# A change to a kernel

A Trainium2 kernel in raw Bass. Each change is traced through the code before it is run; then its result is given, and at the end why.

## The inputs

From the reference program:

~~~python
D_MODEL = 1024
BATCH = 1
SEQ = 256
DEPTH = 2
HEAD_DIM = 64
N_Q_HEADS = 8
N_KV_HEADS = 2
GQA_GROUP = N_Q_HEADS // N_KV_HEADS
ATTN_WIDTH = N_Q_HEADS * HEAD_DIM
KV_WIDTH = N_KV_HEADS * HEAD_DIM
QKV_COLS = ATTN_WIDTH + 2 * KV_WIDTH
CONV_WIDTH = D_MODEL - ATTN_WIDTH
IN_COLS = QKV_COLS + 3 * CONV_WIDTH
D_FF = 2752
BLOCK = 128
WINDOW = 128
N_BUCKETS = 32
MAX_DISTANCE = 128
GRID_W = 64
ROPE_THETA = 10000.0
SHORT_K = 3
HYENA_EMB = 33
HYENA_FILTER_WIDTH = 64
HYENA_MIN_DECAY = math.log(1e-2) / 0.3
HYENA_MAX_DECAY = math.log(1e-2) / 1.5
EPS = 1e-6
NEG_INF = -1e30
N_EVEN = (DEPTH + 1) // 2
N_ODD = DEPTH // 2
DEPTH_2 = 1
MEM_LEN = 256
LRU_WIDTH = 512
LRU_BLOCKS = 8
LRU_BLOCK = LRU_WIDTH // LRU_BLOCKS
CONV_WIDTH_2 = 4
LRU_C = 8.0
MLA_HEADS = 8
QK_NOPE = 64
QK_ROPE = 32
QK_HEAD = QK_NOPE + QK_ROPE
V_DIM = 64
Q_LORA = 256
KV_LORA = 128
MLA_WIDTH = MLA_HEADS * V_DIM
Q_BLOCK = 128
MIX_WIDTH = LRU_WIDTH + MLA_WIDTH
OFF_Y = LRU_WIDTH
MEM_HEADS = 4
def setup_inputs(seed=0):
    out = dict(first_inputs(seed))
    for name, value in second_inputs(seed + 1).items():
        if name != "x":
            out[name + "_2"] = value
    return out
def setup_inputs(seed=0):
    import zlib
    import numpy as np
    out = dict(_drawn_inputs(seed))
    spreads = {}
    factors = {'rel_table': 3.23,
     'norm_g': 3.282,
     'a_qk_g': 8.0,
     'a_sink': 8.0,
     'b_conv_b': 7.248,
     'c_qk_g': 8.0,
     'd_conv_b': 4.168,
     'd_f_b1': 4.389,
     'd_f_b2': 4.673,
     'd_f_b3': 3.906,
     'd_f_freq': 7.364,
     'lru_b_a_2': 64.0,
     'lru_b_i_2': 64.0,
     'q_a_norm_2': 2.679,
     'mla_q_norm_2': 3.827,
     'mla_k_norm_2': 2.885,
     'mem_attn_norm_2': 8.0,
     'mem_norm_2': 8.0,
     'mem_q_norm_2': 8.0,
     'mem_k_norm_2': 8.0,
     'ffn_conv_b_2': 64.0,
     'lru_conv_b_2': 3.65,
     'lru_out_norm_2': 4.334,
     'mla_out_norm_2': 4.944,
     'ffn_norm_2': 8.0}
    for name, (base, spread) in spreads.items():
        noise = np.random.default_rng([zlib.crc32(name.encode()), seed]).standard_normal(out[name].shape)
        drawn = base * np.exp(spread * noise) if base else spread * noise
        out[name] = __import__('jax').numpy.asarray(drawn.astype(out[name].dtype))
    for name, factor in factors.items():
        out[name] = (out[name] * factor).astype(out[name].dtype)
    return out
~~~

## The kernel

This version passes the check below. Parts that the changes do not touch are left out, as marked.

~~~python
import math
import numpy as np
import concourse.bass as bass
from concourse import mybir
ACT = mybir.ActivationFunctionType
ALU = mybir.AluOpType
AXX = mybir.AxisListType.X
F32 = mybir.dt.float32
F32R = mybir.dt.float32r
I32 = mybir.dt.int32
P = 128
S = 256
D = 1024
KD = D // P
# ... lines 15 to 18 left out
MOD_COLS = ITEM // KD
# ... lines 20 to 22 left out
HEAD_MODS = 6
# ... lines 24 to 33 left out
    at, out = 0, {}
# ... lines 35 to 38 left out
PARAM, N_PARAM = columns([
    ("c", 8), ("b_mod", 144), ("norm_g", 48), ("a_qg", 1), ("a_kg", 1), ("c_qg", 1), ("c_kg", 1),
# ... lines 41 to 45 left out
    ("eps", 1), ("inv", 1), ("halfpi", 1)])
CONST, N_CONST = columns([
    ("ones", P), ("ident", P), ("ind2", 8 * 16), ("ind1", 8 * 16), ("indt", 8 * P), ("swap", P), ("swap96", P), ("krsel", P),
    ("cf", 2 * S), ("sf", 2 * S), ("ci", 2 * S), ("si", 2 * S), ("cos", S), ("sin", S)])
# ... lines 50 to 64 stand in the diff
    units = []
    def ffn(f):
        for c in range(NFF + 1):
            names = [("w1", f, c), ("w3", f, c)] if c < NFF else []
            names += [("w2", f, c - 1)] if c > 0 else []
            items.append((("ffn", f, c), UNIT * len(names)))
            units.extend((n, ("ffn", f, c), UNIT * k) for k, n in enumerate(names))
            if c in MODS_OF.get(f, {}):
                items.append((("mod", MODS_OF[f][c]), ITEM))
    def proj(name, n):
        for k in range(0, n, 3):
            items.append(((name, k // 3), min(3, n - k) * UNIT))
            if name == "win0" and k + 3 in WIN_MODS:
                items.append((("mod", WIN_MODS[k + 3]), ITEM))
# ... lines 79 to 85 left out
    items.append((("lru", 0), 2048))
    items.append((("mla", 0), 2 * 768 + 768 + 512))
# ... lines 88 to 91 left out
ITEMS, UNITS = stream_plan()
# ... lines 93 to 109 left out
    def mark(self, family, *key, n=1):
        self.now[family] = self.now.get(family, 0) + n
        assert (family, key) not in self.found, (family, key)
        self.found[family, key] = self.now[family]
        return self.sem(family), n
    def at(self, family, *key):
        if self.known is not None:
            return self.sem(family), self.known[family, key]
        return self.sem(family), 1
def build(nc, stream, param_d, const_d, bias_d, filter_d, x_d, mem_d, pos_d, out_d, known):
    sig = Signals(nc, known)
    mark, at = sig.mark, sig.at
# ... lines 122 to 131 left out
    SQ = chunks("SQ", KD)
# ... lines 133 to 137 left out
    knorm, cond = sb("knorm", 8), sb("cond", 8)
    acc_mod = sb("acc_mod", 2 * MOD_COLS)[:, :].rearrange("p (a n) -> p a n", a=2)
    modv = sb("modv", 144)
# ... lines 141 to 144 left out
    pr = att[:, 0:1024].rearrange("p (a q k) -> p a q k", a=2, q=2)
    pt = att[:, 1024:2048].rearrange("p (a k q) -> p a k q", a=2, k=2)
    V = att[:, 2048:3072].rearrange("p (t n) -> p t n", t=2)
# ... lines 148 to 154 stand in the diff
    mod_slots = [scr[:, 0:ITEM], scr[:, ITEM:2 * ITEM], pr_flat[:, 0:ITEM], att[:, :]]
    rel = scr[:, ITEM:2 * ITEM].rearrange("p (h m) -> p h m", m=384)
    sc = scr[:, 0:1024].rearrange("p (a q k) -> p a q k", a=2, q=2)
# ... lines 158 to 164 left out
    def prm(name, i=0, n=1, rows=P):
        a = PARAM[name][0] + i
        return par[0:rows, a:a + n]
# ... lines 168 to 176 left out
    ones = cst("ones")
    ident = cst("ident")
    def slot(name):
        i = PLACE[name] % RING
        return ring[:, i * ITEM:i * ITEM + COLS[name]]
    def landed(name):
        if name[0] == "mod":
            k = MOD_SLOT[name[1]]
            return sig.sem(f"mod_landed{k}"), 16 * sum(MOD_SLOT[i] == k for i in range(name[1] + 1))
# ... lines 186 to 192 stand in the diff
        if name[0] in ("lru", "mla"):
            return [("lru_product", 1, 1, 3) if name[0] == "lru" else ("v_product", 1)]
        last = {}
        for u, (_, item, _) in enumerate(UNITS):
# ... lines 197 to 199 left out
    def unit_used(u):
        name = UNITS[u][0]
        if name[0] in ("w1", "w3", "w2"):
            if name[0] == "w2" and name[2] == NFF - 1:
                return "ffn_out", name[1], KD - 1
            return {"w1": "w1_used", "w3": "ffn_up", "w2": "ffn_down"}[name[0]], *name[1:]
# ... lines 206 to 210 left out
    def raw(u):
        _, item, col = UNITS[u]
        return slot(item)[:, col:col + UNIT]
# ... lines 214 to 228 left out
    NORMS = {}
# ... lines 230 to 247 left out
    HEADS = {
# ... lines 249 to 255 left out
    ROPES = {"c": (cst("cos"), cst("sin"), cst("swap"), P), "mq": (mrope[0:96, 0, :], mrope[0:96, 1, :], cst("swap96", 0, 96, 96), 96),
# ... lines 257 to 293 left out
    sq_f = SQ.rearrange("p c t -> p (c t)").rearrange("p (a t c) -> p a t c", a=2, t=2)
# ... lines 295 to 303 left out
    def scaled(k, c):
        return ("normed" if "out" in NORMS[k] else "scaled"), k, c
# ... lines 306 to 309 left out
    with nc.Block() as block:
        @block.sync
        def _(sp):
            sp.dma_start(par[:, :], param_d).then_inc(*mark("par_in", n=16))
            sp.dma_start(con[:, 0:2 * P], const_d[:, 0:2 * P]).then_inc(*mark("ones_in", n=16))
            for name, n in ITEMS:
                if name[0] == "mod":
                    i = name[1]
                    k = MOD_SLOT[i]
                    for p in [p for p in range(i) if MOD_SLOT[p] == k][-1:]:
                        sp.wait_ge(*at(*mod_read(p)))
                    if i == MODS_OF[1][0]:
                        sp.wait_ge(*at("low_att", "a", 3))
                        sp.wait_ge(*at("low_conv", 0, 3))
                    sp.dma_start(mod_slots[k], stream[ITEM_AT[name], :, 0:n]).then_inc(sig.sem(f"mod_landed{k}"), 16)
                else:
                    i = PLACE[name]
                    if i >= RING:
                        for w in item_read(WEIGHTS[i - RING]):
                            sp.wait_ge(*at(*w))
                    sp.dma_start(slot(name), stream[ITEM_AT[name], :, 0:n])\
                        .then_inc(sig.sem(f"slot_landed{i % RING}"), 16)
                if name == ("ffn", 0, 0):
                    sp.dma_start(con[:, 2 * P:N_CONST], const_d[:, 2 * P:N_CONST]).then_inc(*mark("con_in", n=16))
                if name == ("mod", 1):
                    sp.dma_start(X, x_d).then_inc(*mark("x_in", n=16))
                if name == ("ffn", 0, 1):
                    sp.dma_start(mix_flat[0:32, 0:N_BIAS], bias_d).then_inc(*mark("bias_in", n=16))
                    sp.dma_start(posi, pos_d.partition_broadcast(P)).then_inc(*mark("pos_in", n=16))
                if name == ("ffn", 0, 12):
                    sp.wait_ge(*at("line_ready"))
# ... lines 341 to 347 stand in the diff
                if name == ("ffn", 2, 1):
                    sp.wait_ge(*at("mod_acc", MODS_OF[2][0] - 1))
                    sp.dma_start(scr[:, 0:N_FILTER], filter_d).then_inc(*mark("filter_in", n=16))
                if name == ("wout2", 0):
                    sp.wait_ge(*at("lru_out", 3))
                    sp.dma_start(memt, mem_d).then_inc(*mark("mem_in", n=16))
            for m in range(KD):
                sp.wait_ge(*at("x_added", "ffn4", m))
                sp.dma_start(out_d[:, m, :], X[:, m, :]).then_inc(*mark("out_stored", m, n=16))
            sp.wait_ge(*at("out_stored", KD - 1))
        @block.tensor
        def _(pe):
            reader = {}
            def take(b, *who):
                if b in reader:
# ... lines 363 to 402 stand in the diff
                def up(c):
                    b = bank[4 + c % 2]
                    take(4 + c % 2, *(("g32", f, c) if f < 4 else ("up_padded", c)))
                    if c == 0:
                        return first_up(b)
                    for a, u in enumerate(up_units(f, c)):
# ... lines 409 to 417 left out
                def first_up(b):
                    units = list(enumerate(up_units(f, 0)))
                    for a, u in units:
                        o = b[:, a * S:(a + 1) * S]
                        for which, w in ((WH, ("high", u)), (WL, low_of(u))):
                            pe.wait_ge(*at(*w))
                            for k in range(KD):
                                if which is WH and a == 0:
                                    pe.wait_ge(*at("norm_high", key, k))
                                pe.matmul(o, part(which, u, k), XH[:, k, :], start=(which is WH and a == 0 and k == 0),
                                          stop=False, skip_group_check=True)
# ... lines 429 to 435 left out
                def down(c):
# ... lines 437 to 441 left out
                    if c == NFF - 1:
                        pe.wait_ge(*at(*low_of(u)))
                        for m in range(KD):
                            for w, x in ((WH, GH), (WH, GL), (WL, GH)):
                                last = pe.matmul(out(m), part(w, u, m), x[:, c % 2, :], start=False, stop=(w is WL),
                                                 skip_group_check=True)
                            last.then_inc(*mark("ffn_out", f, m))
                        return
                    for m in range(KD):
                        if c == 0 and m % 2 == 0:
                            take(m // 2, "x_added", f"ffn{f}", m + 1)
                        pe.matmul(out(m), part(WH, u, m), GH[:, c % 2, :], start=(c == 0 and m % 2 == 0), stop=False,
                                  skip_group_check=True)
                        pe.matmul(out(m), part(WH, u, m), GL[:, c % 2, :], start=False, stop=False, skip_group_check=True)
                    pe.wait_ge(*at(*low_of(u)))
                    for m in range(KD):
                        last = pe.matmul(out(m), part(WL, u, m), GH[:, c % 2, :], start=False, stop=False,
                                         skip_group_check=True)
                    last.then_inc(*mark("ffn_down", f, c))
                for c in range(NFF + 1):
# ... lines 462 to 465 left out
                    if c - 2 in mods:
                        mod_sum(mods[c - 2])
                    if f == 0 and c == 8:
                        pe.wait_ge(*at("bias_in"))
                        take(6, "line_ready")
# ... lines 471 to 474 left out
            def filter_step(c):
                if c in (2, 4, 6):
                    i = c // 2 - 1
                    take(6, "net_arg", i)
# ... lines 479 to 482 left out
                if 8 <= c < 12:
                    a, t = (c - 8) // 2, c % 2
                    take(6 + t, "decayed", a, t)
# ... lines 486 to 498 stand in the diff
                    take(6 + f, "spectrum", a, f)
                    pe.wait_ge(*at("even_odd"))
# ... lines 501 to 504 left out
            def proj(name, high, low, between=lambda j: None):
                q = PROJ[name]
                kc, per = q["kc"], q["per"]
                def passes(j, parts):
# ... lines 509 to 511 left out
                    for p in parts:
                        w, x = {"hh": (WH, XH), "hl": (WH, XL), "lh": (WL, XH)}[p]
                        if p == "hh":
                            take(b, *copied(name, j))
# ... lines 516 to 518 left out
                        for t in (range(2) if tokens else (0,)):
                            for k in range(kc):
# ... lines 521 to 525 left out
                                last = pe.matmul(o, lhs, rhs, start=first, stop=(p == parts[-1] and k == kc - 1),
                                                 skip_group_check=True)
# ... lines 528 to 535 left out
            def head_sum(k):
                N = HEADS[k]
# ... lines 538 to 544 left out
            def head_spread(k):
                N = HEADS[k]
# ... lines 547 to 563 left out
            def attention(a, waits):
                A = ATT[a]
# ... lines 566 to 578 left out
                for h in range(n):
                    take(6 + h % 2, "turned", a, h)
                    pe.wait_ge(*at("probs", a, h))
                    for t in range(2):
                        for u in range(2):
                            last = pe.transpose(bank[6 + h % 2][:, u * S + t * P:u * S + (t + 1) * P],
                                                pr[:, h % 2, t, u * P:(u + 1) * P], ident)
# ... lines 586 to 590 left out
                    if h % per == 0:
                        take(b, *att_read(a, h // per))
# ... lines 593 to 595 left out
                                         start=(u == 0), stop=(u == 1))
                    last.then_inc(*mark("attended", a, h))
            pe.wait_ge(*at("ones_in"))
# ... lines 599 to 607 stand in the diff
                    norm(("sub", 1, 0))
# ... lines 609 to 615 stand in the diff
                    attention("a", [("head_normed", "a", 5)])
                else:
                    head_sum("c")
                    for t in range(2):
                        take(4 + t, "z_copied", t)
                        if t == 0:
                            pe.wait_ge(*at("z_ready"))
                        for c in range(4):
                            last = pe.transpose(bank[4 + t][:, c * P:(c + 1) * P], X1[:, c, t * P:(t + 1) * P], ident)
# ... lines 625 to 627 left out
                    for f in range(2):
                        for a2 in range(2):
                            take(2 * f + a2, "spectra_mult", f)
# ... lines 631 to 635 left out
                    for c in range(4):
                        take(c, "convolved", c)
# ... lines 638 to 687 left out
            norm("lru")
            norm("mla")
            proj("wout2", *[lambda k, f=f: (f, "lru", k) if k < 4 else (f, "mla", k - 4) for f in ("norm_high", "norm_low")])
            norm("mem")
            proj("wmk", *norm_parts("mem"))
            for i in range(4):
                u = UNIT_AT["wmv", i]
                for which, x, what in ((WH, XH, "high"), (WH, XL, None), (WL, XH, "low")):
                    if what:
                        pe.wait_ge(*(at("high", u) if what == "high" else at(*low_of(u))))
                    for t in range(2):
                        if i == 0 and what == "high":
                            take(4 + t, "mv_copied", t)
                        for k in range(2):
                            kk = 2 * i + k
                            last = pe.matmul(bank[4 + t], x[:, kk, t * P:(t + 1) * P], part(which, u, k, 512),
                                             start=(kk == 0 and what == "high"), stop=(kk == 7 and what == "low"),
                                             skip_group_check=True)
                last.then_inc(*mark("mv_used", i))
            head_norm("memk")
            norm("memx")
            proj("wmq", *norm_parts("memx"))
            head_norm("memq")
            attention("e", [("head_normed", "memq", 3), ("mv_copied", 1)])
            proj("wmo", lambda k: ("mixed", "e", k), lambda k: ("low_att", "e", k))
            norm("ffn2")
# ... lines 714 to 719 stand in the diff
                    u = cursor[0]
                    act.wait_ge(*landed(UNITS[u][1]))
                    if u >= PARTS:
# ... lines 723 to 725 left out
            def load_table(func):
                act.activation(small[:, 24:25], prm("eps"), func).then_inc(*mark("table", cursor[1]))
                act.wait_ge(*at("table", cursor[1]))
                cursor[1] += 1
            def squares(k, waits):
                N = NORMS[k]
                for w in sq_read[-1:]:
                    act.wait_ge(*at(*w))
                sq_read.append(("stat_sum", k) if "out" in N else ("norm_low", k, N["n"] - 1))
                for c in range(N["n"]):
                    for w in waits(c):
                        act.wait_ge(*at(*w))
                    act.activation(SQ[:, c, :], N["src"][:, c, :], ACT.Square).then_inc(*mark("squared", k, c))
            def norm(k, waits):
                load_table(ACT.Sqrt)
                squares(k, waits)
# ... lines 742 to 748 stand in the diff
                for c in range(N["n"]):
                    act.wait_ge(*at("scaled", k, c))
                    o = XH[:, N["at"] + c, :]
                    if N["shift"] is None:
                        ins = act.activation(o, SQ[:, c, :], ACT.Copy)
                    else:
                        ins = act.activation(o, SQ[:, c, :], ACT.Identity, bias=N["shift"][:, c:c + 1])
                    ins.then_inc(*mark("norm_high", k, c))
            def added(stage):
                return lambda c: [("x_added", stage, c)]
            def ffn(f):
                split_to(up_units(f, 0)[1])
                for c in range(NFF):
# ... lines 762 to 780 left out
                    if c > 0:
                        split_to(UNIT_AT["w2", f, c - 1] + PARTS)
            def start_step(c):
                if c == 12:
                    act.wait_ge(*at("pos_reduced"))
                    act.activation(mrope[:, 1, :], mrope[:, 1, :], ACT.Sin).then_inc(*mark("mrope", 0))
                    act.activation(mrope[:, 0, :], mrope[:, 0, :], ACT.Sin, scale=-1.0, bias=prm("halfpi"))\
                        .then_inc(*mark("mrope", 1))
                if c == 14:
                    act.wait_ge(*at("lam_abs"))
                    act.activation(rates[:, 0:8], rates[:, 32:40], ACT.Exp, scale=-1.0).then_inc(*mark("lam_exp"))
            def filter_step(c):
# ... lines 793 to 796 left out
                if c in (12, 13):
# ... lines 798 to 800 left out
                    act.wait_ge(*at("decayed", a, 1))
                    ins = act.activation(sq_f[:, a], h_dec[:, a], ACT.Square)
# ... lines 803 to 809 stand in the diff
                    a, f = (c - 17) // 2, (c - 17) % 2
                    act.wait_ge(*at("spectrum_sum", a, f))
                    act.activation(KF[:, a, f, :], bank[6 + f], ACT.Copy).then_inc(*mark("spectrum", a, f))
            def copies(name, dst, ahead=PARTS, between=lambda j: None):
# ... lines 814 to 816 left out
                for j in range(n):
# ... lines 818 to 821 left out
                    between(j)
# ... lines 823 to 827 left out
            def head_squares(k, waits):
                N = HEADS[k]
                for w in waits + sq_read[-1:]:
                    act.wait_ge(*at(*w))
                sq_read.append(("head_sum", k))
                for j, s in enumerate(N["src"]):
                    last = act.activation(SQ[0:N["rows"], j, :], s, ACT.Square)
                last.then_inc(*mark("head_squared", k))
            def head_root(k):
# ... lines 837 to 839 left out
                act.activation(hstd[o:o + 16, :], bank[6][o:o + 16, 0:S], ACT.Sqrt, bias=par[o:o + 16, a:a + 1],
                               scale=1.0 / HEADS[k]["width"]).then_inc(*mark("head_root", k))
            def attention(a):
                A = ATT[a]
                n = len(A["heads"])
                def exps(h):
# ... lines 846 to 848 left out
                    if A["sink"]:
                        act.activation(small[:, 8 + 2 * (h % 2):10 + 2 * (h % 2)], small[:, 2 * (h % 2):2 * (h % 2) + 2],
                                       ACT.Exp, bias=prm("sink", h)).then_inc(*mark("sink_exped", a, h))
                    for t in range(2):
                        src = sc[:, h % 2, t, :] if A["sink"] else bank[4 + h % 2][:, t * S:(t + 1) * S]
                        last = act.activation(pr[:, h % 2, t, :], src, ACT.Exp, bias=small[:, 2 * (h % 2) + t:2 * (h % 2) + t + 1],
                                              scale=1.0 if A["sink"] else A["scale"],
# ... lines 856 to 873 left out
            act.activation(cond[:, :], prm("c", 0, 8), ACT.Silu).then_inc(*mark("cond"))
# ... lines 875 to 895 left out
            for d in range(2):
                for g in range(2):
                    for c in range(4):
# ... lines 899 to 901 left out
                        act.activation((L_R if g == 0 else L_I)[:, c, :], bank[c][:, 0:S], ACT.Sigmoid,
                                       bias=prm("l_ba" if g == 0 else "l_bi", 4 * d + c)).then_inc(*mark("lru_gate", d, g, c))
# ... lines 904 to 911 left out
                act.activation(L_T, L_T, ACT.Sqrt, scale=-1.0).then_inc(*mark("lru_mult", d))
# ... lines 913 to 929 left out
            norm("lru", lambda c: [("lru_out", c)])
            norm("mla", lambda c: [("mixed", "m", c)])
            splits("wout2", 8)
            norm("mem", lambda c: [("mem_in",)])
# ... lines 934 to 941 left out
            norm("memx", added("wout2"))
# ... lines 943 to 946 left out
            splits("wmo", 4)
            norm("ffn2", added("wmo"))
# ... lines 949 to 959 stand in the diff
            def link(ins):
                steps[0] += 1
                ins.then_inc(*mark("dve_step", steps[0]))
                dve.wait_ge(*at("dve_step", steps[0]))
            def split_to(last):
                while cursor[0] <= min(last, len(UNITS) - 1):
# ... lines 966 to 971 left out
            def reduce_angle(x, k, *done):
                link(dve.tensor_scalar(k, x, 1.0 / (2 * math.pi), MAGIC, ALU.mult, ALU.add))
                link(dve.tensor_scalar(k, k, MAGIC, None, ALU.subtract))
                for p in TWO_PI:
                    link(dve.scalar_tensor_tensor(x, k, -p, x, ALU.mult, ALU.add))
                dve.tensor_scalar(x, x, PI_IN, -PI_IN, ALU.min, ALU.max).then_inc(*mark(*done))
            def norm(k):
                norm_root(k)
# ... lines 980 to 993 stand in the diff
                    dve.wait_ge(*at("norm_high", k, c))
                    xl, xh = XL[:, N["at"] + c, :], XH[:, N["at"] + c, :].bitcast(F32)
                    if N["shift"] is None:
                        ins = dve.tensor_tensor(xl, SQ[:, c, :], xh, ALU.subtract)
                    else:
                        ins = dve.scalar_tensor_tensor(xl, SQ[:, c, :], N["shift"][:, c:c + 1], xh, ALU.add, ALU.subtract)
# ... lines 1000 to 1013 stand in the diff
                    dve.wait_ge(*at("mod_added", i))
                    dve.scalar_tensor_tensor(adav[:, 3 * l + k, 0, :], mod_cols(l, k, 1), 1.0,
                                             prm("norm_g", (3 * l + k) * 8, 8), ALU.add, ALU.mult)\
                        .then_inc(*mark("ada_in", l, k))
                if i in gate_done:
                    l, k = gate_done[i]
                    dve.wait_ge(*at("mod_added", i))
                    dve.tensor_scalar(adav[:, 3 * l + k, 1, :], mod_cols(l, k, 2), 1.0 if k == 1 else 0.5, None, ALU.mult)\
                        .then_inc(*mark("ada_gate", l, k))
            def mod_acc(i):
                w = mod_slots[MOD_SLOT[i]].rearrange("p (k n) -> p k n", k=KD)
                a = acc_mod[:, i % 2, :]
                dve.wait_ge(*landed(("mod", i)))
                link(dve.tensor_scalar(a, w[:, 0, :], cond[:, 0:1], None, ALU.mult))
                for k in range(1, KD - 1):
                    link(dve.scalar_tensor_tensor(a, w[:, k, :], cond[:, k:k + 1], a, ALU.mult, ALU.add))
                dve.scalar_tensor_tensor(a, w[:, KD - 1, :], cond[:, KD - 1:KD], a, ALU.mult, ALU.add)\
                    .then_inc(*mark("mod_acc", i))
            def add_x(stage, m, src, gate):
                if gate is None:
                    ins = dve.tensor_tensor(X[:, m, :], src, X[:, m, :], ALU.add)
                else:
                    ins = dve.scalar_tensor_tensor(X[:, m, :], src, gate[:, m:m + 1], X[:, m, :], ALU.mult, ALU.add)
                ins.then_inc(*mark("x_added", stage, m))
            def conv(o, src, first, taps, w, b, last=None):
                tap = lambda k: src[:, first + k:first + k + S]
                link(dve.tensor_scalar(o, tap(0), w(0), b, ALU.mult, ALU.add))
# ... lines 1041 to 1046 left out
            def ffn(f):
                mods = MODS_OF.get(f, {})
                split_to(up_units(f, 0)[1])
                if f == 4:
                    link(dve.memset(gu[:, :, :, :], 0.0))
                    dve.memset(small[:, 0:1], 0.0).then_inc(*mark("gu_pads"))
                for c in range(NFF):
# ... lines 1054 to 1069 left out
                    dve.tensor_tensor(G32, SG[:, c % 2, :], second, ALU.mult).then_inc(*mark("g32", f, c))
# ... lines 1071 to 1099 left out
            def start_step(c):
                if c == 9:
                    dve.wait_ge(*at("line_sum"))
                    dve.wait_ge(*at("bias_in"))
                    dve.tensor_tensor(line, bank[6][0:8, :], bst("mask", 8), ALU.add).then_inc(*mark("line_ready"))
# ... lines 1105 to 1116 left out
                if c == 15:
# ... lines 1118 to 1122 left out
                    link(dve.tensor_scalar(s, z2, 1.0 / 19, 1.0 / 17, ALU.mult, ALU.add))
                    for m in (15, 13, 11, 9, 7, 5, 3, 1):
                        link(dve.tensor_tensor(s, s, z2, ALU.mult))
                        link(dve.tensor_scalar(s, s, 1.0 / m, None, ALU.add))
                    link(dve.tensor_tensor(s, s, z, ALU.mult))
                    link(dve.tensor_scalar(z, prm("l_lam", 0, 8), -1.0, 0.0, ALU.mult, ALU.max))
                    link(dve.scalar_tensor_tensor(s, s, 2.0, z, ALU.mult, ALU.add))
                    dve.tensor_scalar(rates[:, 40:48], s, -LRU_C, None, ALU.mult).then_inc(*mark("lru_rate"))
            def filter_step(c):
                arg, turns = net[0:64, 0, :], net[0:64, 1, :]
                if c in (2, 4, 6):
                    i = c // 2 - 1
                    dve.wait_ge(*at("net_product", i))
                    dve.tensor_scalar(arg, bank[6][0:64, 0:S], prm("f_b", i, rows=64), prm("f_freq", rows=64), ALU.add, ALU.mult)\
# ... lines 1137 to 1146 left out
                    ins.then_inc(*mark("decayed", a, t))
                if c == 13:
                    dve.wait_ge(*at("decayed", 1, 1))
# ... lines 1150 to 1156 stand in the diff
                n = PROJ[name]["n"]
                u0 = first_unit(name)
                split_to(u0)
                for j in range(n):
# ... lines 1161 to 1164 left out
                    between(j)
# ... lines 1166 to 1178 left out
            def head_norm(k):
                N = HEADS[k]
                o = N["base"]
                dve.wait_ge(*at("head_root", k))
                dve.reciprocal(hrstd[o:o + 16, :], hstd[o:o + 16, :]).then_inc(*mark("head_rstd", k))
                for j, s in enumerate(N["src"]):
                    dve.wait_ge(*at("head_spread", k, j))
                    dve.scalar_tensor_tensor(s, s, N["gain"][j], bank[j % 4][0:N["rows"], 0:S], ALU.mult, ALU.mult)\
                        .then_inc(*mark("head_normed", k, j))
            def rope(k):
                cos, sin, _, r = ROPES[k]
                for j, s in enumerate(HEADS[k]["src"]):
# ... lines 1191 to 1196 left out
                    dve.tensor_tensor(s, s, t, ALU.add).then_inc(*mark("rotated", k, j))
            def attention(a):
                A = ATT[a]
# ... lines 1200 to 1203 left out
                def maxima(h):
# ... lines 1205 to 1208 left out
                    if A["sink"]:
                        for t in range(2):
                            ins = dve.scalar_tensor_tensor(sc[:, h % 2, t, :], bank[4 + h % 2][:, t * S:(t + 1) * S], A["scale"],
                                                           rel[:, h, P * (1 - t):P * (1 - t) + S], ALU.mult, ALU.add)
# ... lines 1213 to 1215 left out
                        ins = dve.tensor_scalar(neg(h), mx, prm("sink", h), -1.0, ALU.max, ALU.mult)
                    else:
                        link(dve.tensor_reduce(mx, bank[4 + h % 2].rearrange("p (q k) -> p q k", q=2), AXX, ALU.max))
                        ins = dve.tensor_scalar(neg(h), mx, -A["scale"], None, ALU.mult)
# ... lines 1220 to 1227 left out
                for h in range(n):
# ... lines 1229 to 1231 left out
                    den = small[:, 4 + 2 * (h % 2):6 + 2 * (h % 2)]
                    if A["sink"]:
                        link(dve.tensor_tensor(den, den, small[:, 8 + 2 * (h % 2):10 + 2 * (h % 2)], ALU.add))
                    rden = small[:, 16 + 2 * (h % 2):18 + 2 * (h % 2)]
                    link(dve.reciprocal(rden, den))
                    for t in range(2):
                        last = dve.tensor_scalar(pr[:, h % 2, t, :], pr[:, h % 2, t, :], rden[:, t:t + 1], None, ALU.mult)
                    last.then_inc(*mark("probs", a, h))
                    if h > 0 and h % per == 0:
                        low(h // per - 1)
# ... lines 1242 to 1252 stand in the diff
                    norm_parts_of(("sub", 0, 0))
                else:
                    norm(("sub", 1, 0))
                ffn(2 * l)
                norm(("sub", l, 1))
                name = f"win{l}"
                if l == 0:
                    dve.wait_ge(*at("line_out"))
                    def gated_conv(j):
# ... lines 1262 to 1265 left out
                        o = MIX[:, 4 + c, :]
                        conv(o, PR[:, 11 + c, :], PADL - 1, 3, lambda k: prm("bconv_w", 4 * k + c), prm("bconv_b", c))
                        link(dve.tensor_tensor(o, o, PR[:, 7 + c, body], ALU.mult))
# ... lines 1269 to 1276 stand in the diff
                    gated_conv(18)
                    dve.wait_ge(*at("product", name, 18))
# ... lines 1279 to 1283 left out
                else:
                    def short_conv(j):
# ... lines 1286 to 1288 left out
                        conv(o, PR[:, j, :], PADL - 1, 3, lambda k: prm("dconv_w", 12 * k + j - 7), prm("dconv_b", j - 7))
                    copies(name, lambda j: proj_dst(name, j), between=lambda j: short_conv(j - 1) if j >= 8 else None)
# ... lines 1291 to 1293 left out
                    for f in range(2):
# ... lines 1295 to 1304 left out
                        dve.tensor_tensor(Y[:, 1, f, :], Y[:, 1, f, :], YT, ALU.add).then_inc(*mark("spectra_mult", f))
                    dve.wait_ge(*at("z_turned", 1))
                    for c in range(4):
                        link(dve.tensor_scalar(X1[:, c, :], X1[:, c, :], prm("skip", c), None, ALU.mult))
                        dve.wait_ge(*at("conv_sum", c))
                        dve.scalar_tensor_tensor(X1[:, c, :], bank[c][:, 0:S], knorm[:, c:c + 1], X1[:, c, :],
                                                 ALU.mult, ALU.add).then_inc(*mark("convolved", c))
# ... lines 1312 to 1329 left out
            for d in range(2):
# ... lines 1331 to 1344 left out
                for c in range(4):
# ... lines 1346 to 1349 left out
                    dve.tensor_tensor_scan(h_, a_, b_, 0.0, ALU.mult, ALU.add).then_inc(*mark("lru_state", d, c))
# ... lines 1351 to 1461 left out
    for n, src in (("a", "a_qk_g"), ("c", "c_qk_g")):
# ... lines 1463 to 1465 left out
    for name, src in (("bconv_w", "b_conv_w"), ("bconv_b", "b_conv_b"), ("dconv_w", "d_conv_w"), ("dconv_b", "d_conv_b"),
                      ("skip", "d_skip"), ("attn_norm", "attn_norm_2"), ("lconv_w", "lru_conv_w_2"),
                      ("lconv_b", "lru_conv_b_2"), ("l_ba", "lru_b_a_2"), ("l_bi", "lru_b_i_2"), ("l_lam", "lru_lambda_2"),
                      ("qa_norm", "q_a_norm_2"), ("kva_norm", "kv_a_norm_2"), ("lru_norm", "lru_out_norm_2"),
                      ("mla_norm", "mla_out_norm_2"), ("mem_attn_norm", "mem_attn_norm_2"), ("mem_norm", "mem_norm_2"),
                      ("memq_norm", "mem_q_norm_2"), ("memk_norm", "mem_k_norm_2"), ("ffn_norm", "ffn_norm_2"),
# ... lines 1472 to 1512 left out
        for g, src in enumerate(("lru_w_a_2", "lru_w_i_2")):
# ... lines 1514 to 1539 left out
    for _ in range(2):
# ... lines 1541 to 1548 left out
~~~

## The check

Each version is built for the chip and then run in the instruction-level simulator with its race detector on. The run must end, and the outputs must be finite and agree with the reference within bounds. A version can fail by a data race, a semaphore race, a deadlock, NaN or inf, wrong values, a read of memory that it has not written, or a refusal by the build. The simulator fills memory that was never written with NaN and refuses most reads of bytes that still belong to an earlier tile.

## Change 1, to the kernel above

~~~diff
--- before.py
+++ after.py
@@ -50,15 +50,15 @@
 BIAS, N_BIAS = columns([("rel_table", 8), ("onehot", 512), ("mask", 512)])
 FILTER, N_FILTER = columns([("z", S), ("w1", 64), ("w2", 64), ("w3", 64), ("w4", 1024), ("decay", 2 * 512)])
 def mod_plan():
-    slot = {i: i % 4 for i in range(18)}
-    slot.update({i: i % 2 for i in range(18, 22)})
+    slot = {i: i % 4 for i in range(20)}
+    slot.update({20: 0, 21: 1})
     slot.update({i: i % 4 for i in range(22, 36)})
     slot.update({i: 2 + i % 2 for i in range(36, 48)})
     ffns = {}
-    for f, (a, b) in enumerate([(HEAD_MODS, 18), (22, 36), (36, 48)]):
+    for f, (a, b) in enumerate([(HEAD_MODS, 20), (22, 36), (36, 48)]):
         n = b - a
         ffns[f] = {(k * (NFF - 1)) // n: a + k for k in range(n)}
-    return slot, ffns, {3 * (i - 18) + 3: i for i in range(18, 22)}
+    return slot, ffns, {3: 20, 6: 21}
 MOD_SLOT, MODS_OF, WIN_MODS = mod_plan()
 def stream_plan():
     items = [(("mod", i), ITEM) for i in range(HEAD_MODS)]
@@ -148,7 +148,7 @@
     small = sb("small", 25)
     rates = sb("rates", 48)
     tmp = chunks("tmp", 2)
-    diag, G32 = tmp[:, 0, :], tmp[:, 1, :]
+    rstd, G32 = tmp[:, 0, :], tmp[:, 1, :]
     mrope = chunks("mrope", 2)
     rel_rows_d = nc.dram_tensor("rel_rows", [P, 8 * 512], F32)
     bank = [nc.alloc_psum_tensor(f"bank{b}", [P, 512], F32)[:, :] for b in range(8)]
@@ -186,7 +186,9 @@
         i = PLACE[name]
         return sig.sem(f"slot_landed{i % RING}"), 16 * (i // RING + 1)
     def on_pe(i):
-        return i < HEAD_MODS and i % 2 == 0
+        return i in (0, 3)
+    def mod_bank(i):
+        return i if i < HEAD_MODS else 7
     def mod_read(i):
         return ("mod_summed" if on_pe(i) else "mod_acc"), i
     def item_read(name):
@@ -341,7 +343,7 @@
                     sp.dma_start(rel_rows_d.ap().rearrange("p (h m) -> h p m", h=8),
                                  line.unsqueeze(1).to_broadcast([8, P, 512])).then_inc(*mark("line_out", n=16))
                 if name == ("win0", 6):
-                    sp.wait_ge(*at("mod_acc", 21))
+                    sp.wait_ge(*at("mod_acc", WIN_MODS[6]))
                     sp.wait_ge(*at("line_out"))
                     skew = bass.AP(rel_rows_d, P - 1, [[8 * 512 - 1, P], [512, 8], [1, 384]])
                     sp.dma_start(rel, skew).then_inc(*mark("rel_in", n=16))
@@ -363,40 +365,29 @@
                     pe.wait_ge(*at(*reader[b]))
                 reader[b] = who
             def mod_sum(i):
-                take(7, "mod_added", i)
+                b = bank[mod_bank(i)]
+                take(mod_bank(i), "mod_added", i)
                 if on_pe(i):
                     w = mod_slots[MOD_SLOT[i]].rearrange("p (k n) -> p k n", k=KD)
                     pe.wait_ge(*landed(("mod", i)))
                     pe.wait_ge(*at("cond"))
                     for j in range(3):
                         for k in range(KD):
-                            last = pe.matmul(bank[7][:, j:j + 1], w[:, k, j * P:(j + 1) * P], cond[:, k:k + 1],
+                            last = pe.matmul(b[:, j:j + 1], w[:, k, j * P:(j + 1) * P], cond[:, k:k + 1],
                                              start=(k == 0), stop=(k == KD - 1))
-                    last.then_inc(*mark("mod_summed", i))
-                    return
-                pe.wait_ge(*at("mod_acc", i))
-                for j in range(3):
-                    last = pe.matmul(bank[7][:, j:j + 1], acc_mod[:, i % 2, j * P:(j + 1) * P], ones[:, 0:1],
-                                     start=True, stop=True)
+                else:
+                    pe.wait_ge(*at("mod_acc", i))
+                    for j in range(3):
+                        last = pe.matmul(b[:, j:j + 1], acc_mod[:, i % 2, j * P:(j + 1) * P], ones[:, 0:1],
+                                         start=True, stop=True)
                 last.then_inc(*mark("mod_summed", i))
             def norm(k):
-                norm_sum(k)
-                norm_spread(k)
-            def norm_sum(k):
                 N = NORMS[k]
-                take(6, *scaled(k, N["n"] - 1))
+                take(6, "stat_root", k)
                 for c in range(N["n"]):
                     pe.wait_ge(*at("squared", k, c))
-                    for t in range(2):
-                        last = pe.matmul(bank[6][:, t:t + 1], SQ[:, c, t * P:(t + 1) * P], ones[:, 0:1],
-                                         start=(c == 0 and t == 0), stop=(c == N["n"] - 1), skip_group_check=True)
+                    last = pe.matmul(bank[6][:, 0:S], ones, SQ[:, c, :], start=(c == 0), stop=(c == N["n"] - 1))
                 last.then_inc(*mark("stat_sum", k))
-            def norm_spread(k):
-                pe.wait_ge(*at("diagonal", k))
-                for t in range(2):
-                    last = pe.matmul(bank[6][:, S + t * P:S + (t + 1) * P], ones, diag[:, t * P:(t + 1) * P],
-                                     start=True, stop=True)
-                last.then_inc(*mark("stat_spread", k))
             def ffn(f):
                 mods = MODS_OF.get(f, {})
                 key = ("sub", f // 2, 2 * (f % 2)) if f < 4 else "ffn2"
@@ -486,13 +477,12 @@
                     pe.wait_ge(*at("net_layer", 2))
                     pe.matmul(bank[6 + t], net[0:64, 2, t * P:(t + 1) * P], fst("w4", 512 * a, 512, 64),
                               start=True, stop=True).then_inc(*mark("filter", a, t))
-                if c == 14:
+                if c == 15:
                     take(6, "knorm_root")
-                    pe.wait_ge(*at("filter_squared"))
+                    pe.wait_ge(*at("filter_power"))
                     for j in range(4):
-                        for i in range(4):
-                            last = pe.matmul(bank[6][:, j:j + 1], sq_f[:, i // 2, i % 2, j * P:(j + 1) * P], ones[:, 0:1],
-                                             start=(i == 0), stop=(i == 3))
+                        last = pe.matmul(bank[6][:, j:j + 1], sq_f[:, 0, 0, j * P:(j + 1) * P], ones[:, 0:1],
+                                         start=True, stop=True)
                     last.then_inc(*mark("knorm_sum"))
                 if 16 <= c < 20:
                     a, f = (c - 16) // 2, c % 2
@@ -599,9 +589,7 @@
             for i in range(HEAD_MODS):
                 mod_sum(i)
                 if i == 1:
-                    norm_sum(("sub", 0, 0))
-                if i == 3:
-                    norm_spread(("sub", 0, 0))
+                    norm(("sub", 0, 0))
             pe.wait_ge(*at("con_in"))
             for l in range(2):
                 if l == 1:
@@ -609,7 +597,7 @@
                 ffn(2 * l)
                 norm(("sub", l, 1))
                 proj(f"win{l}", *norm_parts(("sub", l, 1)),
-                     between=lambda j: mod_sum(WIN_MODS[j - 1]) if l == 0 and j - 1 in WIN_MODS else None)
+                     between=lambda j: mod_sum(WIN_MODS[j - 3]) if l == 0 and j - 3 in WIN_MODS else None)
                 a = "ac"[l]
                 if l == 0:
                     head_norm("a")
@@ -714,6 +702,7 @@
             ffn(4)
         @block.scalar
         def _(act):
+            rstd_read = []
             sq_read, cursor = [], [0, 0]
             def split_to(last):
                 while cursor[0] <= min(last, len(UNITS) - 1):
@@ -742,7 +731,10 @@
                 N = NORMS[k]
                 act.wait_ge(*at("stat_sum", k))
                 width = {2: 256, 1: 128, 4: 512, 8: 1024}[N["n"]]
-                act.activation(small[:, 20:22], bank[6][:, 0:2], ACT.Sqrt, bias=prm("eps"), scale=1.0 / width)\
+                for w in rstd_read[-1:]:
+                    act.wait_ge(*at(*w))
+                rstd_read.append(scaled(k, N["n"] - 1))
+                act.activation(rstd, bank[6][:, 0:S], ACT.Sqrt, bias=prm("eps"), scale=1.0 / width)\
                     .then_inc(*mark("stat_root", k))
                 if "out" in N:
                     return
@@ -803,7 +795,7 @@
                     if a == 1:
                         ins.then_inc(*mark("filter_squared"))
                         sq_read.append(("knorm_sum",))
-                if c == 15:
+                if c == 16:
                     act.wait_ge(*at("knorm_sum"))
                     act.activation(knorm[:, 4:8], bank[6][:, 0:4], ACT.Sqrt, bias=prm("eps")).then_inc(*mark("knorm_root"))
                 if 17 <= c < 21:
@@ -949,11 +941,16 @@
             ffn(4)
         @block.gpsimd
         def _(pool):
-            for u in range(len(UNITS)):
+            for u, (name, _, _) in enumerate(UNITS):
                 if low_engine(u) == "pool":
                     pool.wait_ge(*at("high", u))
                     pool.tensor_tensor(part_all(WL, u), raw(u), part_all(WH, u).bitcast(F32), ALU.subtract)\
                         .then_inc(*mark("low_pool", u))
+                if name == ("w2", 2, 12):
+                    pool.wait_ge(*at("filter_squared"))
+                    pool.tensor_tensor(sq_f[:, 0], sq_f[:, 0], sq_f[:, 1], ALU.add).then_inc(*mark("filter_both"))
+                    pool.wait_ge(*at("filter_both"))
+                    pool.tensor_tensor(sq_f[:, 0, 0], sq_f[:, 0, 0], sq_f[:, 0, 1], ALU.add).then_inc(*mark("filter_power"))
         @block.vector
         def _(dve):
             steps, cursor = [0], [0]
@@ -980,14 +977,10 @@
                 norm_parts_of(k)
             def norm_root(k):
                 dve.wait_ge(*at("stat_root", k))
-                link(dve.reciprocal(small[:, 22:24], small[:, 20:22]))
-                for t in range(2):
-                    last = dve.tensor_scalar(diag[:, t * P:(t + 1) * P], ident, small[:, 22 + t:23 + t], None, ALU.mult)
-                last.then_inc(*mark("diagonal", k))
+                link(dve.reciprocal(rstd, rstd))
             def norm_parts_of(k):
                 N = NORMS[k]
                 n = N["n"]
-                dve.wait_ge(*at("stat_spread", k))
                 if k[0] == "sub":
                     dve.wait_ge(*at("ada_in", k[1], k[2]))
                 def low(c):
@@ -1000,14 +993,14 @@
                     ins.then_inc(*mark("norm_low", k, c))
                 for c in range(n):
                     o = N["out"][:, c, :] if "out" in N else SQ[:, c, :]
-                    dve.scalar_tensor_tensor(o, N["src"][:, c, :], N["gain"][:, c:c + 1], bank[6][:, S:2 * S],
+                    dve.scalar_tensor_tensor(o, N["src"][:, c, :], N["gain"][:, c:c + 1], rstd,
                                              ALU.mult, ALU.mult).then_inc(*mark(*scaled(k, c)))
                 if "out" not in N:
                     for c in range(n):
                         low(c)
             def mod_add(i):
                 dve.wait_ge(*at("mod_summed", i))
-                dve.tensor_tensor(modv[:, 3 * i:3 * i + 3], bank[7][:, 0:3], prm("b_mod", 3 * i, 3), ALU.add)\
+                dve.tensor_tensor(modv[:, 3 * i:3 * i + 3], bank[mod_bank(i)][:, 0:3], prm("b_mod", 3 * i, 3), ALU.add)\
                     .then_inc(*mark("mod_added", i))
                 if i in in_done:
                     l, k = in_done[i]
@@ -1150,7 +1143,7 @@
                     dve.tensor_tensor(eo[:, 0], h_dec[:, 0], h_dec[:, 1], ALU.add)
                 if c == 14:
                     dve.tensor_tensor(eo[:, 1], h_dec[:, 0], h_dec[:, 1], ALU.subtract).then_inc(*mark("even_odd"))
-                if c == 16:
+                if c == 17:
                     dve.wait_ge(*at("knorm_root"))
                     link(dve.reciprocal(knorm[:, 0:4], knorm[:, 4:8]))
             def copies(name, dst, ahead=PARTS, between=lambda j: None):
@@ -1242,11 +1235,14 @@
                 low(n // per - 1)
             dve.wait_ge(*at("par_in"))
             dve.wait_ge(*at("cond"))
-            for i in range(HEAD_MODS):
-                if not on_pe(i):
-                    mod_acc(i)
-                if i == 3:
-                    norm_root(("sub", 0, 0))
+            for i in (1, 2):
+                mod_acc(i)
+            for i in range(3):
+                mod_add(i)
+            norm_root(("sub", 0, 0))
+            for i in (4, 5):
+                mod_acc(i)
+            for i in (3, 4, 5):
                 mod_add(i)
             for l in range(2):
                 if l == 0:
@@ -1269,8 +1265,8 @@
                     def between(j):
                         if j in WIN_MODS:
                             mod_acc(WIN_MODS[j])
-                        if j - 2 in WIN_MODS:
-                            mod_add(WIN_MODS[j - 2])
+                        if j - 4 in WIN_MODS:
+                            mod_add(WIN_MODS[j - 4])
                         if j >= 16:
                             gated_conv(j - 1)
                     copies(name, lambda j: proj_dst(name, j), between=between)
~~~

### Trace

1. Hunks in diff order.
 - `mod_plan`: mods 18 and 19 move to slots 2 and 3; 20 and 21 take slots 0 and 1; `MODS_OF[0]` covers 6..19; `WIN_MODS` is `{3: 20, 6: 21}`.
 - `tmp[:, 0, :]` is `rstd` instead of `diag`.
 - `on_pe` is 0 and 3; `mod_bank` gives banks 0..5 for the head mods.
 - SP: the `rel` wait is on mod 21 through `WIN_MODS[6]`.
 - PE: `mod_sum` banks; one `norm` summing squares through `ones` into `bank[6][:, 0:S]`; knorm sum moves from c=14 to 15 with a single chunk; head order; mod sums in win0 three steps later.
 - ACT: Sqrt into `rstd` with `rstd_read`; `knorm_root` at c=16.
 - Pool: two adds on `sq_f`, signals `filter_both` and `filter_power`.
 - DVE: in-place reciprocal, SBUF `rstd` as operand, `mod_bank`, knorm at 17, head order, `mod_add` at j-4.

2. Slot plan. D_FF 2752 gives `NFF` 22. For 14 mods, `(k*21)//14` is 0,1,3,4,6,7,9,10,12,13,15,16,18,19: mod 6 at c=0, mod 12 at c=9, mod 19 at c=19. PE's `mods[c - 2]` reaches c=21. FFN 1 has the same count and even first index. Reloads: mod 4 follows `mod_summed` 0, mod 7 follows `mod_summed` 3, mod 18 follows `mod_acc` 14, mod 20 follows `mod_acc` 16, mod 22 (slot 2) now follows `mod_acc` 18. `landed` counts are taken from the same map, and with these reload waits each slot semaphore has one DMA in flight. This closes.

3. Do mods 18 and 19 in `pr_flat` and `att` collide with win0's outputs? DVE reads both in `ffn(0)`, before `norm(("sub", 0, 1))`. ACT or DVE copies into those buffers need products, which need norm parts, which need DVE's `scaled`, later on the strict FIFO DVE queue. Where the PR pads are filled is left out; layer 1 fills slots 2 and 3 with mods right through ffn 2 as well, so nothing printed places pads earlier. No printed conflict.

4. Window mods. Stream: item (win0,0), mod 20, item (win0,1), mod 21. DVE accumulates 20 at j=3 and 21 at j=6; PE sums at j=6 and j=9; DVE adds at j=7 and j=10. The PE-to-DVE lag stays one step. `acc_mod[:, 0]` at mod 20 was last used by 18, `acc_mod[:, 1]` at mod 21 by 19, both added in ffn 0. `rel` overwrites slot 1 after `mod_acc` 21, its last occupant. SP waits there after item (win0,6), while j=6 needs only items up to 3. No cycle.

5. Head order. PE: sum 0 (landed, cond), sum 1 (`mod_acc` 1), norm, sums 2,3,4,5. DVE: acc 1 and 2, add 0,1,2, root, acc 4 and 5, add 3,4,5. `mod_acc(4)` rewrites `acc_mod[:, 0]` after add 2; `mod_acc(5)` rewrites slot 1 after add 1. DVE's add 2 waits PE sum 2, which follows the norm; the norm needs only ACT squares and x. `stat_root` needs `stat_sum`. No cycle. Increments for `mod_acc` are 1,2,4,5 then 6 on one engine, so numbered waits stay exact. Mod 5 completes the scale and shift of sub (0,0), six items.

6. Banks 0..5 in the head: `take(mod_bank(i), "mod_added", i)` leaves a reader. The first `up` takes bank 4 behind `mod_added` 4, bank 5 behind 5, and `down` takes 0..3 behind 0..3. Two engines on one bank × quadrant would be a collision, as the Trainium skill's PSUM page says; the waits stand between them. Each `j` column's accumulation closes before the next begins, so bit clearing harms none.

7. Norm. `ones` is 128×128 and SQ is [128, 256]; the output is 256 fp32, 1 KiB, in one bank. Each row receives the same column total, so Sqrt and reciprocal give 1/rms on every partition, the value the diagonal spread used to give. Start is only on c=0. Bank 6's last reader is now ACT's Sqrt, and `take(6, "stat_root", k)` names it. DVE writes `SQ` in `scaled` after `stat_root`, which follows PE's read. The removed `stat_spread` wait guarded a PSUM read that no longer exists.

8. `rstd` has a new writer, ACT. Does it overtake DVE reads? `rstd_read` holds the previous norm's last `scaled` (or `normed`), after which the in-order DVE has finished reading. The reciprocal is followed by `link`, which matters since the skill's VectorE page says the DRAIN does not make a same-engine read safe. Other uses of `tmp[:, 0]` (the `t` in `rope` may be one) are left out. The chain: the norms after attention need PE stat sums issued after attention, which needs rotated heads where `rope` ran. `sub` norms after the first wait on `x_added` from DVE. The order of the qa and kva norms against `rope` is not printed.

9. Pool. At unit ("w2", 2, 12) its low part is emitted first, then it waits `filter_squared`. Could the squares need a later low part? They need `decayed` 1,1, from PE's step 11, and ACT's step 13, whose up units precede w2 12 in item 13. ACT's split for step 13 wants w2 12 used, whose low part is already emitted. No printed cycle. Both adds are fp32 SBUF, legal for GpSimd; the second waits `filter_both`. Shapes are [128, 2, 512], then [128, 512]; the total equals the old four-chunk sum. The next `SQ` writer waits `knorm_sum`, after `filter_power`.

10. knorm timing. PE step 15 sums; PE step 16 does `take(6, "spectrum", 0, 0)`, so it waits for `knorm_root`, now in ACT's own step 16. Does ACT step 16 need anything PE issues after this? ACT may need up(16) and the use of w2 15 by down(15). Lines 462-465, ahead of the mod sum, are left out, but that is where up and down fit, since only left-out lines 471-474 follow the printed tail. DVE reads the root at 17, ACT's previous step. The old DVE `net_product` wait likewise matched PE within one step. No cycle appears.

11. Semaphore families: `diagonal` and `stat_spread` go, `filter_both` and `filter_power` come, so the count is unchanged. SBUF is unchanged. Duplicate keys in `mark`: none, as each norm and mod is still marked once.

12. The riskiest new access is ACT's Sqrt into `tmp[:, 0, :]` while DVE might still read it; `rstd_read.append(scaled(k, N["n"] - 1))` closes it for norms. Next is the step-16 bank 6 wait. Neither leads to a printed fault, so the forecast is a pass, with doubt left on hidden uses of `tmp`.

Verdict before the run: it passes the check (chance of passing: 77 in 100).

### Result

The version passed the check.

## Why change 1 passed

A near version deadlocked:

~~~text
DeadlockException: Deadlock detected!
simulate(): machine quiescent with 74 timeline(s) still parked — deadlock:
  core 0 I-13862: parked on SemWait { wait: SyncWait { sync_type: semaphore, id: 197, ant_name: Some("scaled"), wait_mode: sem_ge_imm, wait_value: Some(17), wait_reg: None }, receive_overhead_ns: 8 }
  core 0 I-15929: parked on SemWait { wait: SyncWait { sync_type: semaphore, id: 133, ant_name: Some("high"), wait_mode: sem_ge_imm, wait_value: Some(98), wait_reg: None }, receive_overhead_ns: 35 }
[cut]
~~~

From that version to this one:

~~~diff
--- before.py
+++ after.py
@@ -51,13 +51,13 @@
 FILTER, N_FILTER = columns([("z", S), ("w1", 64), ("w2", 64), ("w3", 64), ("w4", 1024), ("decay", 2 * 512)])
 def mod_plan():
-    slot = {i: i % 4 for i in range(18)}
-    slot.update({18: 0, 19: 1})
-    slot.update({i: i % 4 for i in range(20, 34)})
-    slot.update({i: 2 + i % 2 for i in range(34, 48)})
+    slot = {i: i % 4 for i in range(20)}
+    slot.update({20: 0, 21: 1})
+    slot.update({i: i % 4 for i in range(22, 36)})
+    slot.update({i: 2 + i % 2 for i in range(36, 48)})
     ffns = {}
-    for f, (a, b) in enumerate([(HEAD_MODS, 18), (20, 34), (34, 48)]):
+    for f, (a, b) in enumerate([(HEAD_MODS, 20), (22, 36), (36, 48)]):
         n = b - a
         ffns[f] = {(k * (NFF - 1)) // n: a + k for k in range(n)}
-    return slot, ffns, {3: 18, 6: 19}
+    return slot, ffns, {3: 20, 6: 21}
 MOD_SLOT, MODS_OF, WIN_MODS = mod_plan()
 def stream_plan():
~~~

The tightest point is which modulation columns exist before `norm` of `("sub", 0, 2)`, the key of `ffn(1)`. `adav[:, 3 * l + k, 0, :]` and `prm("norm_g", (3 * l + k) * 8, 8)` point to three sublayers per layer, and the 144 columns of `modv` over six of them give 24 columns per sublayer. With three columns per mod, sublayer (0,2) starts at column 48. Its first 16 columns, which the head covers with six mods for (0,0), end at column 63, in mod 21.

In the passing version, `{3: 20, 6: 21}` accumulates mods 20 and 21 at win0 steps 3 and 6, and DVE adds them at 7 and 10, well before that norm. The near version has `{3: 18, 6: 19}` and `(20, 34)`: mod 21 comes at c=1 of `ffn(1)`. DVE's `norm_parts_of` first executes `dve.wait_ge(*at("ada_in", k[1], k[2]))`, while the `mod_add(21)` that would raise it stands later on the same queue.

The message fits. Sub (0,0) and (0,1) give 8 + 8 = 16 `scaled` increments, so `wait_value: Some(17)` is the first chunk of (0,2). The likely waiter is ACT's `act.wait_ge(*at("scaled", k, c))`. DVE's own `ada_in` wait is in the cut part. The `high` wait at 98 is likely a consequence. The deciding rule comes from the code: an in-order queue cannot wait for its own later increment.

On a chip. No chip run of this version is shown, and a pass in the simulator leaves that open.

The trace in hindsight. The forecast was right, but the trace missed the real risk. Step 4 found the window adds at j=7 and j=10, yet compared them with slots, not with the consumer `ada_in`. Step 5 did the column count only for sub (0,0). Step 12's riskiest access, ACT overwriting `rstd`, is a different one.

Step 1 is false in "mod sums in win0 three steps later": the delay after `mod_acc` goes from `j - 1` to `j - 3`, so they move two steps.

Steps 3, 8, 9 and 10 rested partly on left-out lines: pads, `rope`'s `t`, splits, and the place of `up` and `down`. The pass settles their doubts for this simulator run: no race on `tmp` or the pads, and no cycle at the Pool adds or the step-16 bank 6 wait.

To carry over. When a schedule moves which chunks of a parameter are produced in which phase, compute the last chunk each consumer needs. Check that its producer precedes the consumer's wait on the same in-order queue, besides checking slot reuse.
